# Softmax of logits minus the one-hot of the labels

A Trainium2 kernel in Tile, and a series of changes to it. Each change is traced through the code, then its result is given.

The 8192 rows of logits are handled as 32 blocks of 256 rows, two rows per partition, in the three slots of the SBUF buffer `X`. For each row group VectorE takes the negated maximum, ScalarE computes the exponential with its sum in `accum_out`, and ScalarE scales the row by VectorE's reciprocal. VectorE then subtracts the one-hot, which it makes by comparing the PSUM buffer `iota` with the label. `nc.sync` issues the loads of logits and `nc.scalar` the stores. All order is made by hand: each `run` call attaches waits and one increment, and from block 3 on the load of block `b` waits on `put` for the stores of block `b - 3`, which used the same slot.

## The reference

~~~python
import numpy as np
def setup_inputs():
    batch, seq_len, vocab = 8, 1024, 8192
    logits = np.random.randn(batch, seq_len, vocab).astype(np.float32)
    labels = np.random.randint(0, vocab, (batch, seq_len)).astype(np.int32)
    return {
        "logits": logits,
        "labels": labels,
    }
def reference(logits: np.ndarray, labels: np.ndarray) -> np.ndarray:
    logits_max = np.max(logits, axis=-1, keepdims=True)
    exp_logits = np.exp(logits - logits_max)
    softmax = exp_logits / np.sum(exp_logits, axis=-1, keepdims=True)
    batch, seq_len, vocab = logits.shape
    one_hot = np.zeros_like(logits)
    batch_idx = np.arange(batch)[:, None]
    seq_idx = np.arange(seq_len)[None, :]
    one_hot[batch_idx, seq_idx, labels] = 1.0
    return (softmax - one_hot).astype(np.float32)
import numpy as _np_drawn
_drawn = setup_inputs
def setup_inputs():
    _np_drawn.random.seed(115843249)
    return _drawn()
~~~

## The kernel

This version passes the check below.

~~~python
from contextlib import ExitStack
import concourse.bass as bass
import concourse.tile as tile
from concourse import mybir
from concourse._compat import with_exitstack
P = 128
G = 2
SLOTS = 3
LOADS = "rrrrr" + "m" * 21 + "rrrrrr"
STORES = "rrrrrrrrrrrrrrrrrrrrrrrrrrrrrrrr"
@with_exitstack
def kernel_body(
    ctx: ExitStack,
    tc: tile.TileContext,
    logits: bass.AP,
    labels: bass.AP,
    out: bass.AP,
):
    nc = tc.nc
    fp32 = mybir.dt.float32
    i32 = mybir.dt.int32
    i16 = mybir.dt.int16
    Act = mybir.ActivationFunctionType
    Alu = mybir.AluOpType
    x_nv = logits.flatten_outer_dims()
    o_nv = out.flatten_outer_dims()
    N, V = x_nv.shape
    T = N // P
    B = T // G
    lab_bp = labels.rearrange("a b -> (a b)").rearrange("(b q) -> b q", q=G * P)
    x_b = x_nv.rearrange("(b p j) v -> b p j v", p=P, j=G)
    o_b = o_nv.rearrange("(b p j) v -> b p j v", p=P, j=G)
    const = ctx.enter_context(tc.tile_pool(name="const", bufs=1))
    psum = ctx.enter_context(tc.tile_pool(name="psum", bufs=1, space=bass.MemoryType.PSUM))
    X = const.tile([P, SLOTS, G, V], fp32)
    lab_raw = const.tile([B, G * P], labels.dtype)
    lab_f = const.tile([B, G, P], fp32)
    ident = const.tile([B, B], fp32)
    lab = const.tile([P, G, B], fp32)
    m, s, r = (const.tile([P, T], fp32, name=n) for n in ("m", "s", "r"))
    iota = psum.tile([P, V], i16)
    lab_ps = iota[:].bitcast(fp32)[:, :T].rearrange("p (j b) -> p j b", j=G)
    with tc.tile_critical():
        sem = tc.alloc_semaphore
        got = [[sem(f"got{i}{q}") for q in range(3)] for i in range(SLOTS)]
        put = [[sem(f"put{i}{q}") for q in range(2)] for i in range(SLOTS)]
        lab_got, dve, act, pe, pool = (sem(n) for n in ("lab_got", "dve", "act", "pe", "pool"))
        count = {}
        def run(engine, waits, counter, method, **operands):
            waits = list(dict.fromkeys(waits))
            for w in waits[:-1]:
                engine.wait_ge(*w)
            instruction = getattr(engine, method)(**operands)
            for w in waits[-1:]:
                instruction._wait_ge(*w)
            step = 16 if method == "dma_start" else 1
            instruction.then_inc(counter, step)
            count[counter.name] = count.get(counter.name, 0) + step
            return counter, count[counter.name]
        w_raw = run(nc.scalar, [], lab_got, "dma_start", out=lab_raw[:], in_=lab_bp)
        w = run(nc.gpsimd, [], pool, "memset", ap=ident[:], constant=0.0)
        w_ident = run(
            nc.gpsimd, [w], pool, "affine_select",
            out=ident[:], in_=ident[:], compare_op=Alu.not_equal, fill=1.0,
            base=0, pattern=[[-1, B]], channel_multiplier=1,
        )
        made = X[:, SLOTS - 1, G - 1, :].bitcast(i16)[:, :V]
        w_made = run(
            nc.gpsimd, [], pool, "iota", out=made, pattern=[[1, V]], base=0, channel_multiplier=0
        )
        step = mybir.dt.size(labels.dtype) // 4
        lab32 = lab_raw[:].bitcast(i32).rearrange("b (p j s) -> b j p s", j=G, s=step)
        w_lab = run(nc.vector, [w_raw], dve, "tensor_copy", out=lab_f[:], in_=lab32[:, :, :, 0])
        for j in range(G):
            w = run(
                nc.tensor, [w_ident, w_lab], pe, "transpose",
                out=lab_ps[:, j, :], in_=lab_f[:, j, :], identity=ident[:],
            )
        w_turned = run(nc.vector, [w], dve, "tensor_copy", out=lab[:], in_=lab_ps)
        w_iota = run(
            nc.vector, [w_turned, w_made], dve, "tensor_scalar",
            out=iota[:].bitcast(i32), in0=made.bitcast(i32), scalar1=0, scalar2=None, op0=Alu.bitwise_or,
        )
        every, rows = slice(0, P), slice(0, G)
        PIECES = {
            "r": [(every, slice(j, j + 1)) for j in range(G)],
            "m": [(slice(0, P, 2), slice(j, j + 1)) for j in range(G)] + [(slice(1, P, 2), rows)],
        }
        def meets(a, b):
            sets = [[set(range(*d.indices(n))) for d, n in zip(p, (P, G))] for p in (a, b)]
            return all(x & y for x, y in zip(*sets))
        loaded, stored, finished = {}, {}, []
        last_made = [((every, slice(G - 1, G)), w_iota)]
        def load(b):
            loaded[b] = []
            before = stored.get(b - SLOTS, last_made if b == SLOTS - 1 else [])
            for q, piece in enumerate(PIECES[LOADS[b]]):
                ps, js = piece
                free = [w for other, w in before if meets(piece, other)]
                w = run(
                    nc.sync, free, got[b % SLOTS][q], "dma_start",
                    out=X[ps, b % SLOTS, js, :], in_=x_b[b, ps, js, :],
                )
                loaded[b].append((piece, w))
        def store(t):
            b, j = divmod(t, G)
            stored.setdefault(b, [])
            for q, piece in enumerate(PIECES[STORES[b]]):
                ps, js = piece
                if js.stop != j + 1:
                    continue
                w = run(
                    nc.scalar, [finished[t]], put[b % SLOTS][q], "dma_start",
                    out=o_b[b, ps, js, :], in_=X[ps, b % SLOTS, js, :],
                )
                stored[b].append((piece, w))
        def row(t):
            return X[:, t // G % SLOTS, t % G, :]
        def row_max(t):
            b, j = divmod(t, G)
            arrived = [w for piece, w in loaded[b] if meets(piece, (every, slice(j, j + 1)))]
            return run(
                nc.vector, arrived, dve, "tensor_reduce",
                out=m[:, t : t + 1], in_=row(t), axis=mybir.AxisListType.X, op=Alu.max, negate=True,
            )
        load(0)
        w_max = row_max(0)
        for t in range(T):
            x = row(t)
            label = lab[:, t % G, t // G : t // G + 1]
            w = run(
                nc.scalar, [w_max], act, "activation",
                out=x, in_=x, func=Act.Exp, bias=m[:, t : t + 1], scale=1.0, accum_out=s[:, t : t + 1],
            )
            w_sum = run(nc.vector, [w], dve, "reciprocal", out=r[:, t : t + 1], in_=s[:, t : t + 1])
            if t + 1 < T:
                if (t + 1) % G == 0:
                    load((t + 1) // G)
                w_max = row_max(t + 1)
            if t > 0:
                store(t - 1)
            n = 1 if t + 1 < T else 2
            cols = [slice(i * V // n, (i + 1) * V // n) for i in range(n)]
            scaled = [
                run(
                    nc.scalar, [w_sum], act, "activation",
                    out=x[:, c], in_=x[:, c], func=Act.Copy, bias=0.0, scale=r[:, t : t + 1],
                )
                for c in cols
            ]
            for c, w in zip(cols, scaled):
                w = run(
                    nc.vector, [w], dve, "scalar_tensor_tensor",
                    out=x[:, c], in0=iota[:, c], scalar=label, in1=x[:, c],
                    op0=Alu.is_equal, op1=Alu.subtract, reverse1=True,
                )
            finished.append(w)
        store(T - 1)
        for b in range(B - SLOTS, B):
            for _, w in stored[b]:
                nc.scalar.wait_ge(*w)
_INS = ['logits', 'labels']
_OUTS = [((8, 1024, 8192), 'float32')]
def kernel(**inputs):
    import numpy as _np
    import concourse.bacc as _bacc
    import concourse.tile as _tile
    from concourse import mybir as _mybir
    from concourse.bass_utils import run_bass_kernel_spmd as _run
    nc = _bacc.Bacc("TRN2", target_bir_lowering=False, num_devices=1)
    arrays, args = {}, []
    for name in _INS:
        a = _np.ascontiguousarray(inputs[name])
        if a.dtype.kind in "iu":
            a = a.astype(_np.int64)
        arrays[f"in_{name}_dram"] = a
        args.append(nc.dram_tensor(f"in_{name}_dram", a.shape, _mybir.dt.from_np(a.dtype), kind="ExternalInput").ap())
    for i, (shape, dtype) in enumerate(_OUTS):
        dt = _mybir.dt.from_np(_np.dtype(dtype))
        args.append(nc.dram_tensor(f"out_{i}_dram", shape, dt, kind="ExternalOutput").ap())
    with _tile.TileContext(nc) as tc:
        kernel_body(tc, *args)
    r = _run(nc, [arrays], core_ids=[0])
    got = tuple(r.results[0][f"out_{i}_dram"] for i in range(len(_OUTS)))
    return got[0]
~~~

## The check

Each version is built for the chip and then run in the instruction-level simulator with its race detector on. The run must end, and the outputs must be finite and agree with the reference within bounds. A version can fail by a data race (a PSUM bank conflict among them), a semaphore race, a deadlock, NaN or inf, wrong values, a read of memory that it has not written, or a refusal by the build. The simulator fills memory that was never written with NaN and refuses most reads of bytes that still belong to an earlier tile. Tile gives a tile its slot at its first write; tiles of one tag take their slots in the order in which the code first writes them, while other ready work may be reordered; a deadlock over slots is found when the kernel is built.

## Change 1, to the kernel above

~~~diff
--- before.py
+++ after.py
@@ -6,7 +6,7 @@
 P = 128
 G = 2
 SLOTS = 3
-LOADS = "rrrrr" + "m" * 21 + "rrrrrr"
+LOADS = "rrrrrwwwwwwwwwwwwwwwwwwwwwrrrrrr"
 STORES = "rrrrrrrrrrrrrrrrrrrrrrrrrrrrrrrr"
 @with_exitstack
 def kernel_body(
@@ -42,7 +42,7 @@
     lab_ps = iota[:].bitcast(fp32)[:, :T].rearrange("p (j b) -> p j b", j=G)
     with tc.tile_critical():
         sem = tc.alloc_semaphore
-        got = [[sem(f"got{i}{q}") for q in range(3)] for i in range(SLOTS)]
+        got = [[sem(f"got{i}{q}") for q in range(2)] for i in range(SLOTS)]
         put = [[sem(f"put{i}{q}") for q in range(2)] for i in range(SLOTS)]
         lab_got, dve, act, pe, pool = (sem(n) for n in ("lab_got", "dve", "act", "pe", "pool"))
         count = {}
@@ -84,7 +84,8 @@
         every, rows = slice(0, P), slice(0, G)
         PIECES = {
             "r": [(every, slice(j, j + 1)) for j in range(G)],
-            "m": [(slice(0, P, 2), slice(j, j + 1)) for j in range(G)] + [(slice(1, P, 2), rows)],
+            "h": [(slice(i, P, 2), rows) for i in range(2)],
+            "w": [(every, rows)],
         }
         def meets(a, b):
             sets = [[set(range(*d.indices(n))) for d, n in zip(p, (P, G))] for p in (a, b)]
~~~

The change loads the 21 middle blocks with one whole-block DMA each instead of three pieces, and allocates two `got` semaphores per slot instead of three. Two things are to be checked: whether each "w" load in `load` waits for the stores of both rows that last used its slot of `X`, and whether every index `q` that `PIECES` yields for a letter in `LOADS` has a semaphore in `got`.

For a "w" block the piece is `(every, rows)`, and `before` is `stored[b - SLOTS]`, with one entry per row, each on its own `put` semaphore. `load(b)` is called in iteration `t = 2b - 1`. The second row of block `b - 3` is row `2b - 5`, and its `store` was called in iteration `2b - 4`. Both entries are present and both meet the piece, so `free` holds both stores. The next store on either semaphore is block `b`'s own, which needs this load, so no other DMA can reach the values.

`LOADS` contains only "r" and "w". "r" yields `q` 0 and 1, "w" yields `q` 0, and `got` has two semaphores per slot, so every index exists. For a "w" block both calls of `row_max` find the one entry of `loaded[b]` and wait on `got[b % SLOTS][0]`. The next DMA on that semaphore belongs to block `b + 3` and waits at least for the store of block `b`'s first row. That store waits for a `scalar_tensor_tensor` which VectorE runs after both maxima, so the DMA comes after both.

Verdict: it passes the check.

Result: the version passed the check.

## Change 2, to the kernel above

~~~diff
--- before.py
+++ after.py
@@ -7,7 +7,6 @@
 G = 2
 SLOTS = 3
 LOADS = "rrrrr" + "m" * 21 + "rrrrrr"
-STORES = "rrrrrrrrrrrrrrrrrrrrrrrrrrrrrrrr"
 @with_exitstack
 def kernel_body(
     ctx: ExitStack,
@@ -102,18 +101,14 @@
                     out=X[ps, b % SLOTS, js, :], in_=x_b[b, ps, js, :],
                 )
                 loaded[b].append((piece, w))
-        def store(t):
+        def store(t, w, c=slice(0, V)):
             b, j = divmod(t, G)
-            stored.setdefault(b, [])
-            for q, piece in enumerate(PIECES[STORES[b]]):
-                ps, js = piece
-                if js.stop != j + 1:
-                    continue
-                w = run(
-                    nc.scalar, [finished[t]], put[b % SLOTS][q], "dma_start",
-                    out=o_b[b, ps, js, :], in_=X[ps, b % SLOTS, js, :],
-                )
-                stored[b].append((piece, w))
+            piece = (every, slice(j, j + 1))
+            w = run(
+                nc.scalar, [w], put[b % SLOTS][j], "dma_start",
+                out=o_b[b, :, j, c], in_=X[:, b % SLOTS, j, c],
+            )
+            stored.setdefault(b, []).append((piece, w))
         def row(t):
             return X[:, t // G % SLOTS, t % G, :]
         def row_max(t):
@@ -138,8 +133,8 @@
                     load((t + 1) // G)
                 w_max = row_max(t + 1)
             if t > 0:
-                store(t - 1)
-            n = 1 if t + 1 < T else 2
+                store(t - 1, finished[t - 1])
+            n = 1 if t + 1 < T else 4
             cols = [slice(i * V // n, (i + 1) * V // n) for i in range(n)]
             scaled = [
                 run(
@@ -148,17 +143,18 @@
                 )
                 for c in cols
             ]
-            for c, w in zip(cols, scaled):
+            for i, (c, w) in enumerate(zip(cols, scaled)):
                 w = run(
                     nc.vector, [w], dve, "scalar_tensor_tensor",
                     out=x[:, c], in0=iota[:, c], scalar=label, in1=x[:, c],
                     op0=Alu.is_equal, op1=Alu.subtract, reverse1=True,
                 )
+                if n > 1 and i % 2 == 1:
+                    store(t, w, slice(cols[i - 1].start, c.stop))
             finished.append(w)
-        store(T - 1)
-        for b in range(B - SLOTS, B):
-            for _, w in stored[b]:
-                nc.scalar.wait_ge(*w)
+        last = {w[0].name: w for b in range(B - SLOTS, B) for _, w in stored[b]}
+        for w in last.values():
+            nc.scalar.wait_ge(*w)
 _INS = ['logits', 'labels']
 _OUTS = [((8, 1024, 8192), 'float32')]
 def kernel(**inputs):
~~~

The change gives `store` its wait and column range as arguments, splits the last row into four compute pieces and two half-row stores, and ends on one wait per `put` semaphore. Two things are to be checked: whether each wait kept in `last` is for its semaphore's full total, and whether the `w` passed to each half-row `store` covers both `scalar_tensor_tensor` pieces it sends.

`last` is keyed by semaphore name and filled in issue order over blocks 29, 30 and 31, so a later store on a semaphore replaces an earlier one. The blocks use slots 2, 0 and 1, which gives six names. Slot 2 serves ten blocks, so `put20` and `put21` are waited on at 160. Slots 0 and 1 serve eleven, so `put00`, `put01` and `put10` are waited on at 176. `put11` takes ten whole rows and two halves, and the entry that stays is 12 × 16 = 192. Each kept value is the full total of its semaphore.

In the last row `n` is 4 and each entry of `cols` spans 2048 columns. `store` is called at `i` 1 and 3, for columns 0 to 4096 and 4096 to 8192. The `w` it gets is the `dve` count of the pair's second `scalar_tensor_tensor`. VectorE's queue is strict FIFO and each of its instructions adds 1 to `dve`, so that count includes the pair's first piece.

Verdict: it passes the check.

Result: the version passed the check.

## Change 3, on top of change 2

~~~diff
--- before.py
+++ after.py
@@ -6,7 +6,9 @@
 P = 128
 G = 2
 SLOTS = 3
-LOADS = "rrrrr" + "m" * 21 + "rrrrrr"
+LEAD_P, LEAD = 16, 16
+MARK = 5
+LOADS = "rrrrrwwwwwwwwwwwwwwwwwwwwwrrrrrr"
 @with_exitstack
 def kernel_body(
     ctx: ExitStack,
@@ -36,14 +38,16 @@
     lab_f = const.tile([B, G, P], fp32)
     ident = const.tile([B, B], fp32)
     lab = const.tile([P, G, B], fp32)
+    mark = const.tile([LEAD_P, MARK * LEAD_P * LEAD_P // 2], fp32)
+    first = const.tile([LEAD_P, B, LEAD], fp32)
     m, s, r = (const.tile([P, T], fp32, name=n) for n in ("m", "s", "r"))
     iota = psum.tile([P, V], i16)
     lab_ps = iota[:].bitcast(fp32)[:, :T].rearrange("p (j b) -> p j b", j=G)
     with tc.tile_critical():
         sem = tc.alloc_semaphore
-        got = [[sem(f"got{i}{q}") for q in range(3)] for i in range(SLOTS)]
+        got = [[sem(f"got{i}{q}") for q in range(2)] for i in range(SLOTS)]
         put = [[sem(f"put{i}{q}") for q in range(2)] for i in range(SLOTS)]
-        lab_got, dve, act, pe, pool = (sem(n) for n in ("lab_got", "dve", "act", "pe", "pool"))
+        lab_got, dve, act, pe, pool, lead, marked = (sem(n) for n in ("lab_got", "dve", "act", "pe", "pool", "lead", "marked"))
         count = {}
         def run(engine, waits, counter, method, **operands):
             waits = list(dict.fromkeys(waits))
@@ -83,19 +87,28 @@
         every, rows = slice(0, P), slice(0, G)
         PIECES = {
             "r": [(every, slice(j, j + 1)) for j in range(G)],
-            "m": [(slice(0, P, 2), slice(j, j + 1)) for j in range(G)] + [(slice(1, P, 2), rows)],
+            "h": [(slice(i, P, 2), rows) for i in range(2)],
+            "w": [(every, rows)],
         }
         def meets(a, b):
             sets = [[set(range(*d.indices(n))) for d, n in zip(p, (P, G))] for p in (a, b)]
             return all(x & y for x, y in zip(*sets))
-        loaded, stored, finished = {}, {}, []
+        loaded, stored, finished, w_lead = {}, {}, [], []
         last_made = [((every, slice(G - 1, G)), w_iota)]
         def load(b):
             loaded[b] = []
-            before = stored.get(b - SLOTS, last_made if b == SLOTS - 1 else [])
+            before = list(stored.get(b - SLOTS, {}).values()) + (last_made if b == SLOTS - 1 else [])
             for q, piece in enumerate(PIECES[LOADS[b]]):
                 ps, js = piece
                 free = [w for other, w in before if meets(piece, other)]
+                if LOADS[b] == "w":
+                    w_lead[:] = [
+                        run(
+                            nc.sync, free, lead, "dma_start",
+                            out=first[:, b, :], in_=x_b[b, :LEAD_P, 0, :LEAD],
+                        )
+                    ]
+                    free = []
                 w = run(
                     nc.sync, free, got[b % SLOTS][q], "dma_start",
                     out=X[ps, b % SLOTS, js, :], in_=x_b[b, ps, js, :],
@@ -108,7 +121,7 @@
                 nc.scalar, [w], put[b % SLOTS][j], "dma_start",
                 out=o_b[b, :, j, c], in_=X[:, b % SLOTS, j, c],
             )
-            stored.setdefault(b, []).append((piece, w))
+            stored.setdefault(b, {})[j] = ((every, slice(j, j + 1)), w)
         def row(t):
             return X[:, t // G % SLOTS, t % G, :]
         def row_max(t):
@@ -119,6 +132,12 @@
                 out=m[:, t : t + 1], in_=row(t), axis=mybir.AxisListType.X, op=Alu.max, negate=True,
             )
         load(0)
+        for n in range(2, LEAD_P):
+            at = MARK * n * (n - 1) // 2
+            w_mark = run(
+                nc.sync, [], marked, "dma_start",
+                out=mark[:n, at : at + MARK * n], in_=x_b[0, :n, 0, : MARK * n],
+            )
         w_max = row_max(0)
         for t in range(T):
             x = row(t)
@@ -152,9 +171,11 @@
                 if n > 1 and i % 2 == 1:
                     store(t, w, slice(cols[i - 1].start, c.stop))
             finished.append(w)
-        last = {w[0].name: w for b in range(B - SLOTS, B) for _, w in stored[b]}
-        for w in last.values():
-            nc.scalar.wait_ge(*w)
+        nc.scalar.wait_ge(*w_lead[0])
+        nc.scalar.wait_ge(*w_mark)
+        for b in range(B - SLOTS, B):
+            for _, w in stored[b].values():
+                nc.scalar.wait_ge(*w)
 _INS = ['logits', 'labels']
 _OUTS = [((8, 1024, 8192), 'float32')]
 def kernel(**inputs):
~~~

The change loads the middle blocks whole, each behind a small DMA into `first` that takes over its waits, adds fourteen DMAs into `mark`, and keys `stored` by row. Two things are to be checked: whether the `X` load with empty `free` is issued only after `nc.sync` has passed the waits given to the `lead` DMA, and whether `lead`, `marked` and `put` are waited on only at values that no later in-flight DMA can help reach.

In a "w" block the `lead` DMA receives `free`, and the `X` load follows it on `nc.sync` with none. The Trainium skill's page "DMA: Bandwidth & Descriptors" places a semaphore wait on the issuing sequencer, before dispatch. The sequencer therefore passes both `put` waits of block `b - 3`, keys 0 and 1 of its `stored` entry, before it reaches the `X` load.

`lead` takes 21 DMAs and is waited on once, at 336. `marked` takes 14, for `n` from 2 to 15, and is waited on once, at 224. Both are totals. The targets are disjoint: `first[:, b, :]` per block, and `mark` columns `at` to `at + MARK * n`, ending at 600 of 640.

A load's `put` value is followed next on its semaphore by block `b`'s store, which needs that load. At the end, both half-row stores wrote key 1 of `stored[31]`. The second value stays, 12 × 16 = 192, the total of `put11`; the other five closing values are totals too.

Verdict: it passes the check.

Result: the version passed the check.

## Change 4, on top of change 1

~~~diff
--- before.py
+++ after.py
@@ -6,6 +6,7 @@
 P = 128
 G = 2
 SLOTS = 3
+LEAD_P, LEAD = 16, 16
 LOADS = "rrrrrwwwwwwwwwwwwwwwwwwwwwrrrrrr"
 STORES = "rrrrrrrrrrrrrrrrrrrrrrrrrrrrrrrr"
 @with_exitstack
@@ -37,6 +38,7 @@
     lab_f = const.tile([B, G, P], fp32)
     ident = const.tile([B, B], fp32)
     lab = const.tile([P, G, B], fp32)
+    first = const.tile([LEAD_P, B, LEAD], fp32)
     m, s, r = (const.tile([P, T], fp32, name=n) for n in ("m", "s", "r"))
     iota = psum.tile([P, V], i16)
     lab_ps = iota[:].bitcast(fp32)[:, :T].rearrange("p (j b) -> p j b", j=G)
@@ -44,7 +46,7 @@
         sem = tc.alloc_semaphore
         got = [[sem(f"got{i}{q}") for q in range(2)] for i in range(SLOTS)]
         put = [[sem(f"put{i}{q}") for q in range(2)] for i in range(SLOTS)]
-        lab_got, dve, act, pe, pool = (sem(n) for n in ("lab_got", "dve", "act", "pe", "pool"))
+        lab_got, dve, act, pe, pool, lead = (sem(n) for n in ("lab_got", "dve", "act", "pe", "pool", "lead"))
         count = {}
         def run(engine, waits, counter, method, **operands):
             waits = list(dict.fromkeys(waits))
@@ -90,7 +92,7 @@
         def meets(a, b):
             sets = [[set(range(*d.indices(n))) for d, n in zip(p, (P, G))] for p in (a, b)]
             return all(x & y for x, y in zip(*sets))
-        loaded, stored, finished = {}, {}, []
+        loaded, stored, finished, w_lead = {}, {}, [], []
         last_made = [((every, slice(G - 1, G)), w_iota)]
         def load(b):
             loaded[b] = []
@@ -98,6 +100,14 @@
             for q, piece in enumerate(PIECES[LOADS[b]]):
                 ps, js = piece
                 free = [w for other, w in before if meets(piece, other)]
+                if LOADS[b] == "w":
+                    w_lead[:] = [
+                        run(
+                            nc.sync, free, lead, "dma_start",
+                            out=first[:, b, :], in_=x_b[b, :LEAD_P, 0, :LEAD],
+                        )
+                    ]
+                    free = []
                 w = run(
                     nc.sync, free, got[b % SLOTS][q], "dma_start",
                     out=X[ps, b % SLOTS, js, :], in_=x_b[b, ps, js, :],
@@ -157,6 +167,7 @@
                 )
             finished.append(w)
         store(T - 1)
+        nc.scalar.wait_ge(*w_lead[0])
         for b in range(B - SLOTS, B):
             for _, w in stored[b]:
                 nc.scalar.wait_ge(*w)
~~~

The change puts a small DMA into `first` before each whole-block load, moves that load's waits onto it, and waits for `lead` at the end. Two things are to be checked: whether the `X` load with empty `free` starts only after the stores that the `lead` DMA waits for, and whether the one wait on `lead` is for the total of all its DMAs.

For a "w" block `free` holds the two `put` values of block `b - 3`, one per row, and `run` puts one wait in front of the `lead` DMA and the other on it. The `X` load is the next instruction on `nc.sync`. According to the Trainium skill's page "DMA: Bandwidth & Descriptors", DMA engines do not wait on semaphores; the issuing sequencer does, before dispatch. The sequencer cannot reach the `X` load until both values are met, so the slot's stores have landed. The `lead` DMA itself may finish after the `X` load, since it writes `first` and `row_max` waits on `got`.

`lead` is incremented by 16 for each of the 21 "w" blocks, 5 to 25. `w_lead[:]` is overwritten each time, so the wait uses the last count, 21 × 16 = 336, the total. Each DMA writes its own `first[:, b, :]`. The closing `put` waits stay single-valued: blocks 29, 30 and 31 use slots 2, 0 and 1 and store each row once.

Verdict: it passes the check.

Result: the version passed the check.

## Change 5, on top of change 2

~~~diff
--- before.py
+++ after.py
@@ -152,9 +152,9 @@
                 if n > 1 and i % 2 == 1:
                     store(t, w, slice(cols[i - 1].start, c.stop))
             finished.append(w)
-        last = {w[0].name: w for b in range(B - SLOTS, B) for _, w in stored[b]}
-        for w in last.values():
-            nc.scalar.wait_ge(*w)
+        for b in range(B - SLOTS, B):
+            for _, w in stored[b]:
+                nc.scalar.wait_ge(*w)
 _INS = ['logits', 'labels']
 _OUTS = [((8, 1024, 8192), 'float32')]
 def kernel(**inputs):
~~~

The change replaces the one closing wait per `put` semaphore with a wait for every entry in `stored` of the last three blocks. Two things are to be checked: whether each value waited for on `put` can be reached only by the DMAs it counts, with no later store on that semaphore in flight, and whether the closing waits cover every store of those blocks.

Row 1 of block 31 is stored on `put[1][1]`. Blocks 1, 4, up to 28 put ten stores on that semaphore, 160 in all. In the last row `n` is 4, so `store` is called at `i` 1 and `i` 3, and two more DMAs follow, counted to 176 and 192. `nc.scalar` issues both, and the second waits only on `dve`, so both can be in flight together. `stored[31]` holds both values, and the closing loop waits for 176 first. The Trainium skill's page "DMA: Bandwidth & Descriptors" explains that a DMA's 16 increments come from engines that finish independently. Increments of the second half can fill the count while the first half is still landing. The wait for 176 does not identify its DMA: a semaphore race.

The coverage holds, with seven entries for seven stores, and the other five semaphores are waited on at their totals. The wait for 192 follows directly, so a chip would not end early; only the simulator's rule is broken.

Verdict: it fails with a semaphore race.

Result: the version failed with a semaphore race.

~~~text
SemaphoreRace: Activation (I-631) waits for semaphore $112 put11 >= 176, which can be met by Activation (I-621) (incremented it to 176) and also by Activation (I-624) (incremented it to 192): on hardware the wait may pass after either.
~~~
